# A change to a kernel

A Trainium2 kernel in raw Bass. Each change is traced through the code before it is run; then its result is given, and at the end why.

## The inputs

From the reference program:

~~~python
D_MODEL = 1024
BATCH = 1
SEQ = 512
DEPTH = 2
CHUNK = 64
N_A_LAYERS = DEPTH // 2
N_B_LAYERS = DEPTH - N_A_LAYERS
RWKV_HEAD = 64
RWKV_HEADS = D_MODEL // RWKV_HEAD
DECAY_LORA = 64
A_LORA = 64
GATE_LORA = 160
LNX_EPS = 64e-5
DA_HEAD_DIM = 64
DA_HEADS = D_MODEL // (2 * DA_HEAD_DIM)
DA_V_DIM = 2 * DA_HEAD_DIM
ROPE_DIM = DA_HEAD_DIM // 4
ROPE_THETA = 500000.0
Q_BLOCK = 128
SUBLN_EPS = 1e-5
D_FF = ((8 * D_MODEL + 3 * 256 - 1) // (3 * 256)) * 256
NORM_EPS = 1e-6
MIX_WIDTH = D_MODEL
BRANCH = MIX_WIDTH // 2
GLA_HEADS = 4
GLA_DK = BRANCH // 2 // GLA_HEADS
GLA_DV = BRANCH // GLA_HEADS
GLA_RANK = 16
GLA_TAU = 16.0
GLA_CHUNK = 64
SGU_GROUPS = 4
SGU_CHUNK = 128
SGU_CH = BRANCH // SGU_GROUPS
RET_HEADS = 4
RET_DK = BRANCH // 2 // RET_HEADS
RET_DV = BRANCH // RET_HEADS
RET_CHUNK = 128
ROPE_BASE = 10000.0
POOL_WINDOWS = (2, 4, 8, 16)
POOL_CH = BRANCH // len(POOL_WINDOWS)
DN_ALPHA = (2 * DEPTH) ** 0.25
DN_BETA = (8 * DEPTH) ** -0.25
LN_EPS = 1e-5
def setup_inputs(seed=0):
    out = dict(first_inputs(seed))
    for name, value in second_inputs(seed + 1).items():
        if name != "x":
            out[name + "_2"] = value
    return out
def setup_inputs(seed=0):
    import zlib
    import numpy as np
    out = dict(_drawn_inputs(seed))
    spreads = {}
    factors = {'rw_w1': 3.249,
     'rw_w2': 3.244,
     'rw_lnx_w': 3.751,
     'kv_g': 3.315,
     'k_norm_g': 5.156,
     'da_q_norm_g': 4.976,
     'da_lam_q2': 3.169,
     'da_subln_g': 5.336,
     'l0_b_a_2': 8.0,
     'l0_gla_norm_g_2': 3.67,
     'l0_sgu_ln_g_2': 8.0,
     'l0_sgu_ln_b_2': 31.238,
     'l0_b_s_2': 3.28,
     'l1_ret_norm_g_2': 3.806,
     'l1_pool_scale_2': 8.0,
     'l1_ln_b_2': 2.806}
    for name, (base, spread) in spreads.items():
        noise = np.random.default_rng([zlib.crc32(name.encode()), seed]).standard_normal(out[name].shape)
        drawn = base * np.exp(spread * noise) if base else spread * noise
        out[name] = __import__('jax').numpy.asarray(drawn.astype(out[name].dtype))
    for name, factor in factors.items():
        out[name] = (out[name] * factor).astype(out[name].dtype)
    return out
~~~

## The kernel

This version passes the check below. Parts that the changes do not touch are left out, as marked.

~~~python
from contextlib import ExitStack
import numpy as np
import concourse.bass as bass
from concourse import mybir
F32 = mybir.dt.float32
F32R = mybir.dt.float32r
BF16 = mybir.dt.bfloat16
I32 = mybir.dt.int32
ALU = mybir.AluOpType
ACT = mybir.ActivationFunctionType
AX = mybir.AxisListType
P = 128
S = 512
D = 1024
KT = D // P
TT = S // P
F = 2816
FT = F // P
HEADS, HN = 16, 64
CH = 64
NCH = S // CH
LAM_INIT = 0.8 - 0.6 * float(np.exp(-0.3))
ALPHA = 4.0 ** 0.25
EXPW = float(np.exp(-0.5))
POOL_WINDOWS = (2, 4, 8, 16)
HEAD_SLOT = (0, 2, 1, 3)
ROUND = 12582912.0
TWO_PI = (6.28125, 0.0019350051879882812, float(2.0 * np.pi - 6.28125 - 0.0019350051879882812))
LEVELS = (4, 8, 16, 32)
CORE_MASKS = ("incl", "strict", "four_t", "four_n", "eye", "lv2", "lv3", "lv4", "lv5")
CST_PARTS = ("ident", "ones", "blkmean", "allmean", "sel64", "sel128", "rot1", "rot2", "incl", "causal", "blk")
CST = {n: i * P for i, n in enumerate(CST_PARTS)}
MISC = len(CST_PARTS) * P
C_EPS6, C_EPSL, C_EPS5, C_INVF, C_WST, C_CNT = MISC, MISC + 1, MISC + 2, MISC + 3, MISC + 4, MISC + 8
NCST = C_CNT + 4 * 16
LOG_GAMMA = np.log(1.0 - 2.0 ** (-5.0 - np.arange(4)))
GAMMA_CHUNK = [float(np.exp(P * g)) for g in LOG_GAMMA]
# ... lines 38 to 42 left out
    def put(name, m):
        c[:, CST[name]:CST[name] + P] = m
# ... lines 45 to 106 left out
ROWS_A = (("g_mix", 16), ("g_ffn", 16), ("rw_mu", 48), ("rw_w0", 8), ("rw_a0", 8), ("rw_k_k", 8), ("rw_k_a", 8),
          ("rw_r_k", 8), ("rw_lnx_w", 8))
ROWS_B = (("rw_lnx_b", 8), ("kv_g", 8), ("l0_ln_g_2", 8), ("l0_ln_b_2", 8), ("l1_ln_g_2", 8), ("l1_ln_b_2", 8),
          ("l0_b_a_2", 2), ("l0_gla_norm_g_2", 4), ("l0_sgu_ln_g_2", 4), ("l0_sgu_ln_b_2", 4), ("l1_ret_norm_g_2", 4),
          ("l1_pool_scale_2", 4), ("da_subln_g", 1), ("k_norm_g", 1), ("da_q_norm_g", 1))
PV = {}
# ... lines 113 to 117 left out
NROWS_B = sum(n for _, n in ROWS_B)
MU_R, MU_W, MU_K, MU_V, MU_A, MU_G = range(6)
class Plan:
    def __init__(self):
        self.slots = []
        self.steps = []
        self.first = {}
        self.count = {}
        self.first_slot = {}
        self.kstart = [0]
        self.taken = []
        self.last_step_of_slot = {}
        self.n_taken = {"A": 0, "D": 0}
# ... lines 131 to 172 left out
PL = make_plan()
X_LAST = ("k", "v", "r", "g1", "a1", "w1", "o", "gu0", "q", "kv", "ao", "gu1", "ega", "eo", "ogc", "oo")
XV = {n: i for i, n in enumerate(("xk", "xv", "xr", "xg", "xa", "xw", "y", "ffn0", "qin", "kvin", "attn", "ffn1",
                                  "even", "evenmix", "odd", "oddmix"))}
NO_XF = ("attn", "even", "evenmix", "odd", "oddmix")
NORM_AT = (0, 8, 16, 24, 28, 32)
def step_end(s):
    return PL.kstart[s + 1]
def slot_end(n):
    s = PL.last_step_of_slot[n]
    name, at, cnt, ks = PL.steps[s]
    return PL.kstart[s] + min(ks, 8 * (n - at + 1))
def xv_last_k(v, k):
    name = X_LAST[v]
    s = PL.first[name] + PL.count[name] - 1
    return PL.kstart[s] + k + 1
class Jobs:
    def __init__(self):
        self.order = []
        self.info = {}
        self.n = {"A": 0, "D": 0}
        self.before = {}
        self.user = {}
    def add(self, key, banks, eng):
        banks = (banks,) if isinstance(banks, int) else tuple(banks)
        self.n[eng] += 1
        self.info[key] = (banks, eng, len(self.order), self.n[eng])
        self.before[key] = [self.user[b] for b in banks if b in self.user]
        for b in banks:
            self.user[b] = ("job", key)
        self.order.append(key)
    def step(self, name):
        for i in range(PL.count[name]):
            s = PL.first[name] + i
            pair = (2 * (s % 2), 2 * (s % 2) + 1)
            self.before[("step", s)] = [self.user[b] for b in pair if b in self.user]
            for b in pair:
                self.user[b] = ("step", s)
ATT_AT = {9: (("root", 0),), 10: (("inv", 0),)}
# ... lines 212 to 215 left out
EVEN_BESIDE = ("eu", "egb", "ega")
EVEN_AT = {1: (("ks", 0),), 31: (("root", 0),), 32: (("wsT", 0),), 33: (("inv", 0),),
# ... lines 218 to 221 left out
ODD_BESIDE = ("op", "ogd", "ogc")
ODD_AT = {0: (("rt", 0),), 1: (("rt", 1),), 3: (("rt", 2),), 4: (("rt", 3),), 8: (("ks", 0),),
# ... lines 224 to 235 left out
    ODD_AT[29 + _t] = (("rmean", _t),)
    ODD_AT[33 + _t] = (("pool", _t), ("sq", _t))
UNITS = ((0, 0), (1, 1), (0, 1), (1, 0))
NLV = 5
def tt_half(lv, q, r):
    return q ^ r if lv % 2 else q
def tt_slot(lv, q, r):
    return q if lv == 1 else tt_half(lv - 1, q, r)
def core_slots(tt):
    t, c = tt < TT, 2 * (tt - 1)
    mine = {
        "start": [("AtX", tt), ("An", tt), ("At", tt)],
        "Ak": [("Ak", tt)], "AV": [("AV", tt)], "Rb": [("Rb", tt)], "Rk": [("Rk", tt)], "kt": [("kt", tt)],
    }
    for lv in range(1, NLV + 1):
        for kind in "GT":
            mine[f"{kind}{lv}"] = [(kind, tt, lv, 0), (kind, tt, lv, 1)]
    chain = {f"{kind}{i}": [(kind, c + i)] for kind in ("X", "U", "SY", "YS") for i in range(2)}
    out = []
    for name in ("start", "X0", "G1", "U0", "T1", "SY0", "G2", "YS0", "T2", "bt", "G3", "X1", "T3", "U1", "G4", "SY1",
                 "T4", "YS1", "Ak", "G5", "Rb", "T5", "AV", "Rk", "kt"):
        if name == "bt":
            out += [("bt", tt)]
        elif name in chain and tt:
            out += chain[name]
        elif name in mine and t:
            out += mine[name]
    return out
def make_jobs():
    j = Jobs()
    for k in range(KT):
        j.add(("xt", k), 4 + k % 2, "A")
    j.add(("rms", 0), 6, "A")
# ... lines 269 to 273 left out
    for k in range(KT):
        j.add(("kinv", k), 6 + k % 2, "D")
    low, high, third, fourth = (0, 1), (2, 3), (4, 5), (6, 7)
    for tt in range(TT + 1):
        for what, n, *lv in core_slots(tt):
            if what == "AtX":
                j.add(("AtX", n), low, "D")
            elif what == "An":
                j.add(("An", n), high, "D")
            elif what == "At":
                j.add(("At", n), fourth, "D")
            elif what == "G":
                j.add(("G", n, *lv), high if lv[1] else low, "D")
            elif what == "T":
                j.add(("T", n, *lv), high if lv[1] else low, "A")
            elif what == "Ak":
                j.add(("Ak", n), fourth, "D")
            elif what in ("Rb", "Rk"):
                j.add((what, n), third, "D")
            elif what in ("AV", "kt", "bt"):
                j.add((what, n), fourth, "A")
            elif what == "X":
                j.add(("X", n), 4, "D")
            elif what == "U":
                j.add(("U", n), fourth, "A")
            elif what == "YS":
                j.add(("S", n), 4, "D")
                j.add(("Y", n), 5, "A")
    for k in range(KT):
        j.add(("gmean", k), 6 + k % 2, "D")
    j.add(("gvar",), 5, "A")
# ... lines 305 to 333 left out
    def sc(i):
        j.add(("sc", i), (2 * (i % 3), 2 * (i % 3) + 1), "A")
# ... lines 336 to 358 left out
        for what, i in EVEN_AT.get(n, ()):
# ... lines 360 to 381 left out
        for what, i in ODD_AT.get(n, ()):
# ... lines 383 to 402 left out
NDMA = {"g1": 1, "elr": 1}
def raw_count(n):
    return sum(NDMA.get(PL.slots[q][0], 2) for q in range(n % 2, n + 1, 2))
# ... lines 406 to 419 left out
def build(nc, t, out):
    JB = make_jobs()
    ctx = ExitStack()
    with ctx:
        base = (nc.sbuf_base + 31) // 32 * 32
        end = nc.sbuf_usable_end
        top = [base]
        def size(shape, dt):
            n = 2 if dt == BF16 else 4
            for s in shape[1:]:
                n *= s
            return (n + 31) // 32 * 32
        def at(name, shape, dt, offset):
            assert offset + size(shape, dt) <= end, (name, offset + size(shape, dt) - end)
            return nc.alloc_sbuf_tensor_at(name, shape, dt, offset=offset)
        def sb(name, shape, dt=F32):
            r = at(name, shape, dt, top[0])
            top[0] += size(shape, dt)
            return r
        def sem(name):
            return ctx.enter_context(nc.semaphore(name))
        x = sb("x", [P, KT, S])
        xf = sb("xf", [P, 2, S])
        rt = sb("rt", [P, S])
# ... lines 444 to 453 left out
        x_at = top[0]
        X_hi = sb("X_hi", [P, KT, S], F32R)
        X_lo = sb("X_lo", [P, KT, S], F32R)
        arena = top[0]
        def here(offset):
            spot = [offset]
            def alloc(name, shape, dt=F32):
                r = at(name, shape, dt, spot[0])
                spot[0] += size(shape, dt)
                return r
            alloc.spot = spot
            return alloc
        a_ = here(arena)
        xtok = a_("xtok", [P, TT, D])
        prow = [a_("prow0", [P, P]), a_("prow1", [NROWS_B, P])]
        heads_f = a_("heads_f", [16, D])
        lamr = a_("lamr", [1, 256])
        lamp = a_("lamp", [1, 128])
        a_ = here(arena)
        h_sb = a_("h_sb", [P, KT, S + 1])
        kf = a_("kf", [P, KT, S])
        raf = here(a_.spot[0])("raf", [P, 2 * KT, S])
        rf = a_("rf", [P, KT, S])
        af = a_("af", [P, KT, S])
        vt = a_("vt", [P, TT, D])
        sgf = a_("sgf", [P, 2, S])
        keep = a_("keep", [P, S])
        pchunk = a_("pchunk", [P, KT, NCH])
        mid_hi = a_("mid_hi", [P, S], F32R)
        mid_lo = a_("mid_lo", [P, S], F32R)
        midf_at = a_.spot[0]
        midf = a_("midf", [P, S])
        lvl = here(midf_at)("lvl", [P, len(CORE_MASKS), CH])
        xs = here(midf_at + size([P, len(CORE_MASKS), CH], F32))("xs", [P, KT, CH])
        Ti = here(midf_at - 2 * size([P, S], F32))("Ti", [P, 2, 2, 4, CH])
        b_ = here(x_at)
        u0 = b_("u0", [P, KT, S])
        u1 = b_("u1", [P, KT, S])
        b_ = here(x_at + size([P, KT, S], F32))
        btok = b_("btok", [P, D])
        ktok = b_("ktok", [P, D])
        state = [b_(f"state{i}", [P, KT, CH]) for i in range(2)]
        us = b_("us", [P, 2, KT, CH])
        b_ = here(w_at)
        TT2 = [b_(f"TT{i}", [P, 2, 2, 2, 4, CH]) for i in range(2)]
        Gs = b_("Gs", [P, 2, KT, CH])
        Rb = b_("Rb", [P, 2, KT, CH])
        Rk = b_("Rk", [P, 2, KT, CH])
        AV = b_("AV", [P, 2, KT, CH])
        b_ = here(raw_at)
        tmp = b_("tmp", [P, 8, S])
        b_ = here(raw_at)
        At = b_("At", [P, 2, KT, CH])
        Lm = [b_(f"Lm{i}", [P, 2, KT, CH]) for i in range(2)]
        Ak = b_("Ak", [P, 2, KT, CH])
        b_ = here(arena + size([P, KT, S + 1], F32))
        sg_hi = b_("sg_hi", [P, 2, S], F32R)
        sg_lo = b_("sg_lo", [P, 2, S], F32R)
# ... lines 512 to 514 left out
        bon_lo = b_("bon_lo", [16, S], F32R)
        b_ = here(arena + size([P, KT, S + 1], F32) + 2 * size([P, KT, S], F32))
        pt8 = b_("pt8", [P, 8, S])
        a_ = here(arena)
        hb_hi = a_("hb_hi", [P, FT, S], F32R)
        hb_lo = a_("hb_lo", [P, FT, S], F32R)
# ... lines 521 to 565 left out
        PAD = max(POOL_WINDOWS)
# ... lines 567 to 579 left out
        psum = ctx.enter_context(nc.psum_tensor("psum", [P, 8, S], F32))
# ... lines 581 to 591 left out
        job_done = sem("job_done")
        job_a, job_d = sem("job_a"), sem("job_d")
# ... lines 594 to 635 left out
        def bank(i, n=S):
            return psum[:, i, 0:n]
        def job_banks(key):
            return JB.info[key][0]
        def wait_done(eng, key):
            eng.wait_ge(job_done, JB.info[key][2] + 1)
        def wait_job(eng, key):
            _, who, _, n = JB.info[key]
            eng.wait_ge(job_a if who == "A" else job_d, n)
        def wait_step(eng, s):
            who, n = PL.taken[s]
            eng.wait_ge(step_a if who == "A" else step_d, n)
        def wait_product(eng, name):
            wait_step(eng, PL.first[name] + PL.count[name] - 1)
        def wait_banks(eng, key):
            for kind, what in JB.before[key]:
                if kind == "job":
                    wait_job(eng, what)
                else:
                    wait_step(eng, what)
        def step_banks(s):
            return 2 * (s % 2), 2 * (s % 2) + 1
        def pcol(name, i=0, rows=slice(0, P)):
            return pv[rows, PV[name] + i:PV[name] + i + 1]
        def c_(name, n=P, o=0):
            return cst[:, CST[name] + o:CST[name] + o + n]
        def wv(tile):
            return tile[:, :].rearrange("p (k c) -> p k c", k=8)
        def xready(v, k):
            return 8 * v + k + 1
        def xf_count(v, k):
            return 8 * (v - sum(1 for n in NO_XF if XV[n] < v)) + k + 1
        def halves(h):
            return slice(64 * h, 64 * h + 64)
        def blocks(ap):
            return ap.rearrange("p b (k c) -> p (b k) c", c=CH)
        def whole(tile):
            return tile[:, :, :, :].rearrange("p b k c -> p (b k) c")
        def mask(name, n=2 * KT):
            at_ = CORE_MASKS.index(name)
            return lvl[:, at_:at_ + 1, :].to_broadcast([P, n, CH])
        def inverse(lv, g, kind):
            return TT2[lv % 2][:, g, :, kind, :, :]
        def split_k(ap, g):
            return ap.rearrange("p b (k c) -> p b k c", c=CH)[:, :, 4 * g:4 * g + 4, :]
        def square_buffer(i):
            return (xf[:, :, :], pt8[:, 6:8, :], sgate[:, :, :], tq2[:, :, :])[i]
        def hn_pe_count(at, k):
            return at - NORM_AT.index(at) + k + 1
# ... lines 685 to 718 left out
            def fill(n):
                if n >= 2:
                    sp.wait_ge(lo_ready, n - 1)
                for dst, src in weight_src(n):
                    sp.dma_start(dst, src).then_inc(raw_full[n % 2], 16)
            def fill_product(name):
                for i in range(sum(1 for q in PL.slots if q[0] == name)):
                    fill(PL.first_slot[name] + i)
# ... lines 727 to 816 left out
        def _(pool):
            seq = [0]
            def link(ins):
                seq[0] += 1
                ins.then_inc(pool_seq, 1)
                pool.wait_ge(pool_seq, seq[0])
            def low(n, dyn=0):
                pool.wait_ge(hi_ready, n + 1 + dyn)
                parts = list(zip(regions(n, weight_raw[n % 2]), regions(n, w_hi[n % 2]), regions(n, w_lo[n % 2])))
                for i, (r, h, l) in enumerate(parts):
                    ins = pool.tensor_tensor(l, r, h.bitcast(F32), ALU.subtract)
                    if i < len(parts) - 1:
                        link(ins)
                ins.then_inc(lo_ready, 1)
                if len(parts) > 1:
                    pool.wait_ge(lo_ready, n + 1)
            def low_product(name):
                for i in range(sum(1 for q in PL.slots if q[0] == name)):
                    low(PL.first_slot[name] + i)
            def low_ffn(layer):
                n0 = PL.first_slot[f"gu{layer}"]
                with pool.Fori(0, FT // 2) as i:
                    for j in range(2):
                        low(n0 + j, 2 * i)
                n0 = PL.first_slot[f"dn{layer}"]
                with pool.Fori(0, 2) as i:
                    for j in range(6):
                        low(n0 + j, 6 * i)
            for name in ("k", "v", "r", "g1", "a1", "a2"):
                low_product(name)
            for k in range(KT):
                pool.wait_ge(prep_d, 6 * k + 1)
                pool.tensor_tensor(h_sb[:, k, 0:S], u1[:, k, :], h_sb[:, k, 0:S], ALU.subtract).then_inc(prep_p, 1)
                pool.wait_ge(prep_a, 5 * k + 3)
                pool.wait_ge(prep_d, 6 * k + 4)
                pool.tensor_tensor(rf[:, k, :], rf[:, k, :], tmp[:, 4 + k % 2, :], ALU.mult).then_inc(prep_p, 1)
            pool.wait_ge(prep_a, 5 * KT)
            wait_product(pool, "w2")
# ... lines 855 to 858 left out
            for tt in range(TT):
                wait_job(pool, ("AtX", tt))
                for g in range(2):
                    for slot in range(2):
                        part = TT2[1][:, g, slot, 1, :, :]
                        pool.tensor_tensor(part, part, mask("eye", 4), ALU.add).then_inc(f_ready, 1)
                pool.wait_ge(at_copied, tt + 1)
                for lv in range(2, NLV + 1):
# ... lines 867 to 909 left out
        def _(act):
            seq = [0]
            def link(ins):
                seq[0] += 1
                ins.then_inc(act_seq, 1)
                act.wait_ge(act_seq, seq[0])
# ... lines 916 to 929 left out
            def high(n, raw_dyn=0, k_dyn=0):
                act.wait_ge(raw_full[n % 2], 16 * raw_count(n) + raw_dyn)
                if n >= 2:
                    act.wait_ge(kstep, slot_end(n - 2) + k_dyn)
                for r, h in zip(regions(n, weight_raw[n % 2]), regions(n, w_hi[n % 2])):
                    last = act.activation(h, r, ACT.Copy)
                last.then_inc(hi_ready, 1)
            def next_slot(s):
                n = PL.steps[s][1]
                if n + 1 < len(PL.slots) and (s == 0 or PL.steps[s - 1][1] != n):
                    high(n + 1)
            def empty(key, out_, func=ACT.Copy, **kw):
                wait_done(act, key)
                act.activation(out_, bank(job_banks(key)[0]), func, **kw).then_inc(job_a, 1)
            def x_high1(v, k, src=None):
                if src is None:
                    act.wait_ge(xf_ready, xf_count(v, k))
                if v:
                    act.wait_ge(kstep, xv_last_k(v - 1, k))
                act.activation(X_hi[:, k, :], src[:, k, :] if src is not None else xf[:, (8 * v + k) % 2, :],
                               ACT.Copy).then_inc(xhi_ready, 1)
            def x_high(v, src=None):
                for k in range(KT):
                    x_high1(v, k, src)
# ... lines 954 to 987 left out
            def head_scale(src, n, at, key, scale, eps, ready, count, hi):
                for k in range(n):
                    if k >= 2:
                        act.wait_ge(hn_pe, hn_pe_count(at, k - 2))
                    act.activation(xf[:, k % 2, :], src[:, k, 0:S], ACT.Square).then_inc(hn_a, 1)
                wait_done(act, key)
                act.activation(rt[0:16, :], psum[0:16, job_banks(key)[0], :], ACT.Sqrt, bias=cst[0:16, eps:eps + 1],
                               scale=scale).then_inc(job_a, 1)
                act.wait_ge(ready, count)
                act.activation(hi[:, :], rt[0:16, :], ACT.Copy).then_inc(kn_h, 1)
            def layer_norm(n):
# ... lines 999 to 1009 left out
                for k in range(KT):
                    act.wait_ge(ln_g, 8 * n + k + 1)
                    act.activation(x[:, k, :], x[:, k, :], ACT.Identity,
                                   bias=pcol(f"l{n}_ln_b_2", k)).then_inc(ln_b, 1)
                    if n == 0:
                        act.wait_ge(ln_b, k + 1)
                        x_high1(XV["odd"], k, x)
            def odd_angles():
                act.wait_ge(ang_d, 1)
                act.activation(csn[:, 1, :], orw[:, 0, :], ACT.Sin)
                act.activation(csn[:, 0, :], orw[:, 0, :], ACT.Sin, scale=0.5).then_inc(ang_a, 1)
# ... lines 1021 to 1061 left out
            for k in range(KT):
                if k >= 2:
                    act.wait_ge(prep_pe, 2 * (k - 2) + 1)
                act.activation(tmp[:, k % 2, :], kf[:, k, :], ACT.Square, scale=pcol("rw_k_k", k)).then_inc(prep_a, 1)
                act.activation(u0[:, k, :], kf[:, k, :], ACT.Copy, scale=pcol("rw_k_k", k)).then_inc(prep_a, 1)
                act.wait_ge(prep_d, 6 * k + 1)
                if k >= 2:
# ... lines 1069 to 1074 left out
                act.wait_ge(prep_p, 2 * k + 1)
                act.activation(h_sb[:, k, 0:S], h_sb[:, k, 0:S], ACT.Exp, scale=-EXPW).then_inc(prep_a, 1)
            wait_done(act, ("ksq",))
            rn = xf[0:16, 1, :]
# ... lines 1079 to 1084 left out
            for tt in range(TT + 1):
                for what, n, *lv in core_slots(tt):
                    if what == "At":
                        wait_job(act, ("At", n))
                        if n:
                            act.wait_ge(level_ready, (NLV - 1) * n)
                        act.activation(whole(At), blocks(psum[:, 6:8, :]), ACT.Copy).then_inc(at_copied, 1)
                    elif what == "T":
                        key = ("T", n, *lv)
                        wait_done(act, key)
                        b = job_banks(key)[0]
                        if lv[0] < NLV:
                            act.activation(TT2[(lv[0] + 1) % 2][:, lv[1], :, :, :, :].rearrange("p b t k c -> p (b t k) c"),
                                           blocks(psum[:, b:b + 2, :]), ACT.Copy).then_inc(job_a, 1)
                        else:
                            act.activation(Ti[:, lv[1], :, :, :].rearrange("p b k c -> p b (k c)"),
# ... lines 1101 to 1108 left out
                    elif what == "AV":
# ... lines 1110 to 1113 left out
                        b = job_banks(key)[0]
                        act.activation(whole(AV), blocks(psum[:, b:b + 2, :]), ACT.Copy).then_inc(job_a, 1)
                    elif what == "U":
                        key = ("U", n)
# ... lines 1118 to 1132 left out
            for k in range(KT):
                wait_job(act, ("gmean", k))
                if k >= 2:
                    act.wait_ge(gn_pe, k - 1)
                act.activation(pt8[:, k % 2, :], h_sb[:, k, 1:S + 1], ACT.Square).then_inc(gn_q, 1)
            wait_done(act, ("gvar",))
            act.activation(rn, psum[0:16, 5, :], ACT.Sqrt, bias=cst[0:16, C_EPSL:C_EPSL + 1],
# ... lines 1140 to 1142 left out
            for k in range(KT):
# ... lines 1144 to 1146 left out
                act.activation(pt8[:, 2 + k % 2, :], h_sb[:, k, 1:S + 1], ACT.Identity, bias=pcol("rw_lnx_b", k),
                               scale=pcol("rw_lnx_w", k)).then_inc(gn_aff, 1)
                empty(("bb", k), pt8[:, 4 + k % 2, :])
                if k >= 1:
# ... lines 1151 to 1335 left out
        def _(dve):
            seq = [0]
            def link(ins):
                seq[0] += 1
                ins.then_inc(dve_seq, 1)
                dve.wait_ge(dve_seq, seq[0])
            def x_low1(v, k, src=None):
                dve.wait_ge(xhi_ready, xready(v, k))
                f = src[:, k, :] if src is not None else xf[:, (8 * v + k) % 2, :]
                dve.tensor_tensor(X_lo[:, k, :], f, X_hi[:, k, :].bitcast(F32), ALU.subtract).then_inc(xlo_ready, 1)
            def split(v, produce):
                for k in range(KT):
                    if 8 * v + k >= 2:
                        dve.wait_ge(xlo_ready, 8 * v + k - 1)
                    produce(k, xf[:, (8 * v + k) % 2, :]).then_inc(xf_ready, 1)
                    if k:
                        x_low1(v, k - 1)
                x_low1(v, KT - 1)
            def norm_scale(i):
                wait_job(dve, ("rms", i))
                dve.reciprocal(rt[:, :], rt[:, :]).then_inc(rt_ready, 1)
                dve.wait_ge(rt_ready, i + 1)
# ... lines 1358 to 1371 left out
            def residual(name, steps=range(4)):
                for i in steps:
                    s = PL.first[name] + i
                    dve.wait_ge(kstep, step_end(s))
                    for m in range(2):
                        last = dve.tensor_tensor(x[:, 2 * i + m, :], x[:, 2 * i + m, :], bank(step_banks(s)[m]),
                                                 ALU.add)
                    last.then_inc(step_d, 1)
# ... lines 1380 to 1395 left out
            def new_state(old, new, key):
                b = bank(job_banks(key)[0]).rearrange("p (h c) -> p h c", h=4)
                for half in range(2):
                    own = c_("blk")[:, 64 * half:64 * half + 1]
                    if old is not None:
                        ins = dve.scalar_tensor_tensor(out=new[:, half:4:2, :], in0=b[:, half:4:2, :], scalar=own,
                                                       in1=old[:, half:4:2, :], op0=ALU.mult, op1=ALU.add)
                    else:
                        ins = dve.tensor_scalar(new[:, half:4:2, :], b[:, half:4:2, :], own, None, ALU.mult)
                ins.then_inc(job_d, 1)
            def layer_norm(n):
# ... lines 1407 to 1421 left out
                for k in range(KT):
                    dve.scalar_tensor_tensor(out=x[:, k, :], in0=x[:, k, :], scalar=pcol(f"l{n}_ln_g_2", k),
                                             in1=rt[:, :], op0=ALU.mult, op1=ALU.mult).then_inc(ln_g, 1)
                    if n == 0 and k:
# ... lines 1426 to 1428 left out
            def head_inverse(key, count, hi, lo):
                wait_job(dve, key)
                dve.reciprocal(rt[0:16, :], rt[0:16, :]).then_inc(kn_f, 1)
                dve.wait_ge(kn_h, count)
                dve.tensor_tensor(lo[:, :], rt[0:16, :], hi[:, :].bitcast(F32), ALU.subtract).then_inc(kn_l, 1)
            wait_done(dve, ("xt", KT - 1))
            dve.memset(h_sb[:, :, 0:1], 0.0)
            norm_scale(0)
            wait_job(dve, ("pv",))
            link(dve.tensor_scalar(omu[:, :], pv[:, PV["rw_mu"]:PV["rw_mu"] + 48], -1.0, 1.0, ALU.mult, ALU.add))
            dve.wait_ge(lam_in, 64)
            l4 = lamr[0:1, :].rearrange("p (a b c) -> p a b c", a=2, b=2)
            link(dve.tensor_tensor(lamp[0:1, :].rearrange("p (a c) -> p a c", a=2), l4[:, :, 0, :], l4[:, :, 1, :],
                                   ALU.mult))
            dve.tensor_reduce(col[0:1, 14:16], lamp[0:1, :].rearrange("p (a c) -> p a c", a=2), AX.X,
                              ALU.add).then_inc(lam_row, 1)
            dve.wait_ge(lam_row, 1)
            for k in range(KT):
                ins = dve.scalar_tensor_tensor(out=h_sb[:, k, 1:S + 1], in0=x[:, k, :], scalar=pcol("g_mix", k),
                                               in1=rt[:, :], op0=ALU.mult, op1=ALU.mult)
            link(ins)
            def mixed(mu):
                def produce(k, f):
                    link(dve.tensor_scalar(f, h_sb[:, k, 1:S + 1], omu[:, 8 * mu + k:8 * mu + k + 1], None, ALU.mult))
                    return dve.scalar_tensor_tensor(out=f, in0=h_sb[:, k, 0:S], scalar=pcol("rw_mu", 8 * mu + k),
                                                    in1=f, op0=ALU.mult, op1=ALU.add)
                return produce
            for v, mu in enumerate((MU_K, MU_V, MU_R, MU_G, MU_A, MU_W)):
                split(v, mixed(mu))
            for n, rows in ((1, slice(64, 128)), (2, slice(0, 64))):
                dve.wait_ge(mid_h, n)
                dve.tensor_tensor(mid_lo[rows, :], midf[rows, :], mid_hi[rows, :].bitcast(F32),
                                  ALU.subtract).then_inc(mid_l, 1)
            wait_product(dve, "w2")
            dve.wait_ge(keep_in, 16)
            for k in range(KT):
                dve.tensor_tensor_scan(u1[:, k, :], keep[:, :], h_sb[:, k, 0:S], 0.0, ALU.mult,
                                       ALU.add).then_inc(prep_d, 1)
                dve.tensor_scalar(xf[:, 0, :], af[:, k, :], -1.0, pcol("rw_k_a", k), ALU.add,
                                  ALU.mult).then_inc(prep_d, 1)
                dve.wait_ge(prep_d, 6 * k + 2)
                dve.wait_ge(prep_a, 5 * k + 2)
                dve.scalar_tensor_tensor(out=kf[:, k, :], in0=xf[:, 0, :], scalar=1.0, in1=kf[:, k, :], op0=ALU.add,
                                         op1=ALU.mult).then_inc(prep_d, 1)
                dve.wait_ge(prep_d, 6 * k + 3)
                if k >= 2:
                    dve.wait_ge(prep_pe, 2 * (k - 2) + 2)
                dve.scalar_tensor_tensor(out=tmp[:, 2 + k % 2, :], in0=rf[:, k, :], scalar=pcol("rw_r_k", k),
                                         in1=kf[:, k, :], op0=ALU.mult, op1=ALU.mult).then_inc(prep_d, 1)
                dve.wait_ge(prep_a, 5 * k + 4)
                dve.wait_ge(prep_d, 6 * k + 4)
                dve.tensor_tensor(kf[:, k, :], kf[:, k, :], tmp[:, 6 + k % 2, :], ALU.mult).then_inc(prep_d, 1)
                dve.tensor_tensor(af[:, k, :], af[:, k, :], tmp[:, 6 + k % 2, :], ALU.mult).then_inc(prep_d, 1)
            wait_job(dve, ("ksq",))
# ... lines 1483 to 1498 left out
            for tt in range(TT + 1):
                for what, n, *lv in core_slots(tt):
# ... lines 1501 to 1510 left out
                    elif what == "At":
                        key = ("At", n)
                        wait_done(dve, key)
                        dve.tensor_tensor(whole(Lm[0]), blocks(psum[:, 6:8, :]), mask("four_t"), ALU.mult
                                          ).then_inc(job_d, 1)
                    elif what == "G":
                        key = ("G", n, *lv)
                        wait_done(dve, key)
                        b = job_banks(key)[0]
                        dve.tensor_tensor(Gs[:, :, 4 * lv[1]:4 * lv[1] + 4, :], split_k(psum[:, b:b + 2, :], 0),
                                          lvl[:, None, CORE_MASKS.index("eye"), None, :].to_broadcast([P, 2, 4, CH]),
                                          ALU.add).then_inc(job_d, 1)
                    elif what == "Ak":
                        key = ("Ak", n)
                        wait_done(dve, key)
                        b = job_banks(key)[0]
                        dve.tensor_tensor(whole(Ak), blocks(psum[:, b:b + 2, :]), mask("strict"), ALU.mult
                                          ).then_inc(job_d, 1)
                    elif what in ("Rb", "Rk"):
                        key = (what, n)
                        wait_done(dve, key)
                        b = job_banks(key)[0]
                        dve.tensor_tensor(whole(Rb if what == "Rb" else Rk), blocks(psum[:, b:b + 2, :]), mask("incl"),
                                          ALU.mult).then_inc(job_d, 1)
                    elif what == "X":
                        key = ("X", n)
                        wait_done(dve, key)
                        wait_job(dve, ("AV", n // 2))
                        dve.tensor_tensor(xs[:, :, :], bank(job_banks(key)[0]).rearrange("p (k c) -> p k c", c=CH),
                                          AV[:, n % 2, :, :], ALU.add).then_inc(job_d, 1)
                    elif what == "YS":
                        key = ("S", n)
                        wait_done(dve, ("Y", n))
                        old, new = state[n % 2], state[(n + 1) % 2]
                        dve.tensor_tensor(new[:, :, :], bank(job_banks(key)[0]).rearrange("p (k c) -> p k c", c=CH),
# ... lines 1546 to 1553 left out
            for k in range(KT):
                key = ("gmean", k)
                wait_done(dve, key)
                dve.tensor_tensor(h_sb[:, k, 1:S + 1], h_sb[:, k, 1:S + 1], bank(job_banks(key)[0]),
                                  ALU.subtract).then_inc(job_d, 1)
            wait_job(dve, ("gvar",))
# ... lines 1560 to 1596 left out
            def scaled(name, dst, steps):
                for i in steps:
                    s = PL.first[name] + i
                    dve.wait_ge(kstep, step_end(s))
                    for m in range(2):
                        ins = dve.tensor_tensor(dst[:, 2 * i + m, :], rt[:, :], bank(step_banks(s)[m]), ALU.mult)
                    ins.then_inc(step_d, 1)
# ... lines 1604 to 1627 left out
            def rotate(n_, src, key, k):
                link(dve.tensor_tensor(tq2[:, 0, :], src[:, k, :], rope[:, 0, :], ALU.mult))
                wait_done(dve, key)
                dve.tensor_tensor(tq2[:, 1, :], bank(job_banks(key)[0]), rope[:, 1, :], ALU.mult).then_inc(job_d, 1)
                wait_job(dve, key)
                dve.tensor_tensor(src[:, k, :], tq2[:, 0, :], tq2[:, 1, :], ALU.add).then_inc(hn_rot, 1)
                dve.wait_ge(hn_rot, 8 * n_ + k + 1)
# ... lines 1635 to 1642 left out
            for i in range(-2, n_i):
                if i >= 0:
                    N = P * (i % TT + 1)
# ... lines 1646 to 1653 left out
                if i + 2 < n_i:
                    b = job_banks(("sc", i + 2))[0]
                    N = P * ((i + 2) % TT + 1)
# ... lines 1657 to 1861 left out
        def _(pe):
            order = [0]
            def begin(key):
                assert JB.order[order[0]] == key, (JB.order[order[0]], key)
                order[0] += 1
                wait_banks(pe, key)
                return job_banks(key)[0]
            def three(ps, w, xx, start, stop):
                (wh, wl), (xh, xl) = w, xx
                pe.matmul(ps, wh, xh, start=start, stop=False, skip_group_check=True)
                pe.matmul(ps, wh, xl, start=False, stop=False, skip_group_check=True)
                return pe.matmul(ps, wl, xh, start=False, stop=stop, skip_group_check=True)
            def two(ps, w, xx):
                pe.matmul(ps, w, xx[0], start=True, stop=False, skip_group_check=True)
                return pe.matmul(ps, w, xx[1], start=False, stop=True, skip_group_check=True)
# ... lines 1877 to 1899 left out
            def ffn(layer):
                s0, v = PL.first[f"gu{layer}"], XV[f"ffn{layer}"]
                with pe.Fori(0, FT // 2) as i:
                    for j in range(2):
                        pe.wait_ge(step_d, PL.taken[s0 + j][1] - 2 + 2 * i)
                        features(s0 + j, v if j == 0 else None, dyn=2 * i, check=False)
                s0 = PL.first[f"dn{layer}"]
                with pe.Fori(0, 2) as i:
                    for j in range(2):
                        pe.wait_ge(step_d, PL.taken[s0 + j][1] - 2 + 2 * i)
                        features(s0 + j, None, hb_hi, hb_lo, dyn=6 * i, check=False,
                                 tile_ready=(ff_lo, FT * layer) if j == 0 else None)
# ... lines 1912 to 1928 left out
            def product(name, v, kind=None):
                for i in range(PL.count[name]):
                    (kind or features)(PL.first[name] + i, v if i == 0 else None)
            def norm_sum(i):
                begin(("rms", i))
                for k in range(KT):
                    pe.wait_ge(sq_ready, 8 * i + k + 1)
                    ins = pe.matmul(bank(6), c_("ones"), square_buffer(i)[:, k % 2, :], start=k == 0, stop=k == KT - 1)
                    ins.then_inc(sq_used if k < KT - 1 else job_done, 1)
            def head_sum(key, n, at, sel):
                b = begin(key)
                for k in range(n):
                    pe.wait_ge(hn_a, at + k + 1)
                    pe.matmul(psum[0:16, b, :], c_(sel, 16, 16 * k), xf[:, k % 2, :], start=k == 0,
                              stop=k == n - 1).then_inc(hn_pe if k < n - 1 else job_done, 1)
# ... lines 1944 to 1993 left out
            pe.wait_ge(zero_ready, 1)
            def product64(out, left, right, units=UNITS, ks=range(KT)):
                for k in ks:
                    for q, r in units:
                        ins = pe.matmul(out(q, r, k), left(q, r, k), right(q, r, k), start=True, stop=True,
                                        skip_group_check=True)
                return ins
            def tok(tt, r):
                return slice(P * tt + CH * r, P * tt + CH * r + CH)
            def pairs(key, tt, left, right, half):
                b = begin((key, tt))
                product64(lambda q, r, k: psum[halves(half(q, r)), b + q, CH * k:CH * k + CH],
                          lambda q, r, k: left[halves(q), k, tok(tt, r)],
                          lambda q, r, k: right[halves(q), k, tok(tt, r)]).then_inc(job_done, 1)
            for tt in range(TT + 1):
                for what, n, *lv in core_slots(tt):
                    if what == "AtX":
                        pairs("AtX", n, af, u0, lambda q, r: q ^ r)
                    elif what == "An":
                        pairs("An", n, u0, af, lambda q, r: r)
                    elif what == "At":
                        pairs("At", n, af, u0, lambda q, r: r)
                    elif what == "Ak":
                        pairs("Ak", n, kf, u0, lambda q, r: r)
                    elif what == "Rb":
                        pairs("Rb", n, af, rf, lambda q, r: 1 - r)
                    elif what == "Rk":
                        pairs("Rk", n, kf, rf, lambda q, r: r)
                    elif what == "G":
                        lv, g = lv
                        if lv == 1:
                            wait_job(pe, ("An", n))
                            wait_job(pe, ("At", n))
                        else:
                            pe.wait_ge(level_ready, (NLV - 1) * n + lv - 1)
                            wait_job(pe, ("T", n, lv - 1, g))
                        b = begin(("G", n, lv, g))
                        left, inv = Lm[(lv + 1) % 2], inverse(lv, g, 0)
                        product64(lambda q, r, k: psum[halves(tt_half(lv, q, r)), b + r, CH * k:CH * k + CH],
                                  lambda q, r, k: left[halves(r), q, 4 * g + k, :],
                                  lambda q, r, k: inv[halves(r), tt_slot(lv, q, r), k, :],
                                  ks=range(4)).then_inc(job_done, 1)
                    elif what == "T":
# ... lines 2037 to 2042 left out
                        if lv < NLV:
                            product64(lambda q, r, k: psum[halves(r), b + tt_half(lv, q, r), CH * k:CH * k + CH],
                                      lambda q, r, k: inv[halves(tt_half(lv, q, r)), tt_slot(lv, q, r), k, :],
                                      lambda q, r, k: Gs[halves(tt_half(lv, q, r)), r, 4 * g + k, :], ks=range(4))
                        at_ = 4 if lv < NLV else 0
                        product64(lambda q, r, k: psum[halves(tt_half(lv + 1, q, r)), b + tt_half(lv, q, r),
                                                       CH * (at_ + k):CH * (at_ + k) + CH],
                                  lambda q, r, k: Gs[halves(tt_half(lv, q, r)), r, 4 * g + k, :],
                                  lambda q, r, k: inv[halves(tt_half(lv, q, r)), tt_slot(lv, q, r), k, :],
                                  ks=range(4)).then_inc(job_done, 1)
                    elif what == "AV":
                        wait_job(pe, ("Ak", n))
                        b = begin(("AV", n))
                        product64(lambda q, r, k: psum[halves(q), b + r, CH * k:CH * k + CH],
# ... lines 2057 to 2075 left out
                    elif what == "X":
# ... lines 2077 to 2082 left out
                        def read(q, k):
                            pe.matmul(psum[halves(q), y, CH * k:CH * k + CH], old[halves(q), k, :], rf[halves(q), k, ck],
                                      start=k == 0, stop=False, skip_group_check=True)
                        def give(q, k):
                            return pe.matmul(psum[halves(q), b, CH * k:CH * k + CH], u0[halves(q), k, ck],
                                             old[halves(q), k, :], start=True, stop=True, skip_group_check=True)
                        for k in range(KT):
                            read(0, k)
# ... lines 2091 to 2095 left out
                    elif what == "U":
# ... lines 2097 to 2100 left out
                            if n // 2 + 1 < TT:
                                pe.wait_ge(at_copied, n // 2 + 2)
                        b = begin(("U", n))
                        r = n % 2
                        product64(lambda q, r, k: psum[halves(1 - r), b + q, CH * k:CH * k + CH],
                                  lambda q, r, k: Ti[halves(q), k // 4, tt_slot(NLV + 1, q, r), k % 4, :],
                                  lambda q, r, k: xs[halves(q), k, :], units=((0, r), (1, r))).then_inc(job_done, 1)
                    elif what in ("SY", "YS"):
                        hv, hu = halves(n % 2), halves(1 - n % 2)
                        if what == "SY":
                            wait_job(pe, ("bt", (n + 1) // 2))
                            wait_job(pe, ("kt", n // 2))
                            wait_job(pe, ("Rk", n // 2))
                            wait_job(pe, ("U", n))
                            wait_banks(pe, ("S", n))
                        else:
                            pe.wait_ge(sy_done, n + 1)
                            order[0] += 2
                        st, y = job_banks(("S", n))[0], job_banks(("Y", n))[0]
                        for k in range(KT):
                            for q in range(2):
                                c, ck = slice(CH * (2 * k + q), CH * (2 * k + q) + CH), slice(CH * k, CH * k + CH)
                                v, u = vt[hv, n // 2, c], us[hu, q, k, :]
                                if what == "SY":
                                    pe.matmul(psum[halves(q), y, ck], v, Rk[hv, q, k, :],
                                              start=False, stop=False, skip_group_check=True)
                                    ins = pe.matmul(psum[halves(q), st, ck], btok[hu, c], u,
                                                    start=k == 0, stop=False, skip_group_check=True)
                                else:
                                    pe.matmul(psum[halves(q), st, ck], ktok[hv, c], v,
                                              start=False, stop=True, skip_group_check=True)
                                    ins = pe.matmul(psum[halves(q), y, ck], u, Rb[hu, q, k, :],
                                                    start=False, stop=True, skip_group_check=True)
                        if what == "SY":
# ... lines 2135 to 2137 left out
            def gvar(k):
                if k == 0:
                    wait_banks(pe, ("gvar",))
                pe.wait_ge(gn_q, k + 1)
                pe.matmul(psum[0:16, 5, :], c_("sel64", 16, 16 * k), pt8[:, k % 2, :], start=k == 0,
                          stop=k == KT - 1).then_inc(gn_pe if k < KT - 1 else job_done, 1)
            wait_job(pe, ("Y", NCH - 1))
            for k in range(KT):
                b = begin(("gmean", k))
                pe.matmul(bank(b), c_("blkmean"), h_sb[:, k, 1:S + 1], start=True, stop=True).then_inc(job_done, 1)
                if k:
                    gvar(k - 1)
# ... lines 2150 to 2217 left out
            def scores(i):
                hd, tq = i // TT, i % TT
                b = begin(("sc", i))
                for sub in range(2):
                    rows = slice(64 * sub, 64 * sub + 64)
                    ins = pe.matmul(psum[:, b + sub, 0:P * (tq + 1)], aq[rows, hd, P * tq:P * tq + P],
                                    ak[rows, hd, 0:P * (tq + 1)], start=True, stop=True)
                ins.then_inc(job_done, 1)
# ... lines 2226 to 2284 left out
            def state_update(key, tt, rows, v):
                b = begin(key)
                for h in range(4):
                    ins = pe.matmul(psum[:, b, P * h:P * h + P], kt2[rows, tt % 2, P * (h // 2):P * (h // 2) + P],
                                    v[rows, tt, P * h:P * h + P], start=True, stop=True)
                ins.then_inc(job_done, 1)
            def outputs(key, tt, tok, state_, q, v):
                b = begin(key)
                n = tok.stop - tok.start
                for h in range(4):
                    o = psum[:, b, n * h:n * h + n]
                    pe.matmul(o, state_[:, h, :], q[:, h // 2, P * tt + tok.start:P * tt + tok.stop], start=True,
                              stop=False)
                    at = P * HEAD_SLOT[h]
                    ins = pe.matmul(o, v[:, tt, P * h:P * h + P], sT[:, tt % 2, at + tok.start:at + tok.stop],
                                    start=False, stop=True)
                ins.then_inc(job_done, 1)
# ... lines 2302 to 2357 left out
                def sum_pair(i):
                    wait_step(pe, PL.first[name] + i)
                    for k in (2 * i, 2 * i + 1):
                        ins = pe.matmul(bank(job_banks(("lm", n))[0]), c_("ones"), x[:, k, :], start=k == 0,
                                        stop=k == KT - 1)
                    if i == 3:
                        ins.then_inc(job_done, 1)
# ... lines 2365 to 2434 left out
_INS = ["x", "g_mix", "g_ffn", "rw_mu", "rw_w_r", "rw_w_k",
# ... lines 2436 to 2443 left out
def kernel(**inputs):
# ... lines 2445 to 2450 left out
    for name in _INS:
        a = _np.ascontiguousarray(inputs[name])
        arrays[f"in_{name}"] = a
        t[name] = nc.dram_tensor(f"in_{name}", a.shape, _mybir.dt.from_np(a.dtype), kind="ExternalInput").ap()
    for name, a in host_constants().items():
        arrays[name] = a
        t[name] = nc.dram_tensor(name, a.shape, _mybir.dt.from_np(a.dtype), kind="ExternalInput").ap()
    out = nc.dram_tensor("out_x", (1, S, D), _mybir.dt.float32, kind="ExternalOutput").ap()
# ... lines 2459 to 2461 left out
~~~

## The check

Each version is built for the chip and then run in the instruction-level simulator with its race detector on. The run must end, and the outputs must be finite and agree with the reference within bounds. A version can fail by a data race, a semaphore race, a deadlock, NaN or inf, wrong values, a read of memory that it has not written, or a refusal by the build. The simulator fills memory that was never written with NaN and refuses most reads of bytes that still belong to an earlier tile.

## Change 1, to the kernel above

~~~diff
--- before.py
+++ after.py
@@ -245,7 +245,7 @@
     t, c = tt < TT, 2 * (tt - 1)
     mine = {
         "start": [("AtX", tt), ("An", tt), ("At", tt)],
-        "Ak": [("Ak", tt)], "AV": [("AV", tt)], "Rb": [("Rb", tt)], "Rk": [("Rk", tt)], "kt": [("kt", tt)],
+        "Ak": [("Ak", tt)], "AV": [("AV", tt)], "Rb": [("Rb", tt)], "kt": [("kt", tt)],
     }
     for lv in range(1, NLV + 1):
         for kind in "GT":
@@ -253,7 +253,7 @@
     chain = {f"{kind}{i}": [(kind, c + i)] for kind in ("X", "U", "SY", "YS") for i in range(2)}
     out = []
     for name in ("start", "X0", "G1", "U0", "T1", "SY0", "G2", "YS0", "T2", "bt", "G3", "X1", "T3", "U1", "G4", "SY1",
-                 "T4", "YS1", "Ak", "G5", "Rb", "T5", "AV", "Rk", "kt"):
+                 "T4", "YS1", "Ak", "G5", "Rb", "T5", "AV", "kt"):
         if name == "bt":
             out += [("bt", tt)]
         elif name in chain and tt:
@@ -287,9 +287,9 @@
             elif what == "T":
                 j.add(("T", n, *lv), high if lv[1] else low, "A")
             elif what == "Ak":
-                j.add(("Ak", n), fourth, "D")
-            elif what in ("Rb", "Rk"):
-                j.add((what, n), third, "D")
+                j.add(("Ak", n), third + fourth, "D")
+            elif what == "Rb":
+                j.add(("Rb", n), third, "D")
             elif what in ("AV", "kt", "bt"):
                 j.add((what, n), fourth, "A")
             elif what == "X":
@@ -489,6 +489,9 @@
         b_ = here(x_at)
         u0 = b_("u0", [P, KT, S])
         u1 = b_("u1", [P, KT, S])
+        apart = (arena - x_at + size([P, KT, S + 1], F32) + size([P, KT, S], F32)) // 4
+        lead = 288
+        wide = here(x_at - 4 * lead)("wide", [P, 2, apart])
         b_ = here(x_at + size([P, KT, S], F32))
         btok = b_("btok", [P, D])
         ktok = b_("ktok", [P, D])
@@ -1523,14 +1526,14 @@
                     elif what == "Ak":
                         key = ("Ak", n)
                         wait_done(dve, key)
-                        b = job_banks(key)[0]
-                        dve.tensor_tensor(whole(Ak), blocks(psum[:, b:b + 2, :]), mask("strict"), ALU.mult
-                                          ).then_inc(job_d, 1)
-                    elif what in ("Rb", "Rk"):
+                        both = psum[:, 4:8, :].rearrange("p b (k a c) -> p (b k) a c", a=2, c=CH)
+                        dve.tensor_tensor(whole(Ak), both[:, :, 0, :], mask("strict"), ALU.mult)
+                        dve.tensor_tensor(whole(Rk), both[:, :, 1, :], mask("incl"), ALU.mult).then_inc(job_d, 1)
+                    elif what == "Rb":
                         key = (what, n)
                         wait_done(dve, key)
                         b = job_banks(key)[0]
-                        dve.tensor_tensor(whole(Rb if what == "Rb" else Rk), blocks(psum[:, b:b + 2, :]), mask("incl"),
+                        dve.tensor_tensor(whole(Rb), blocks(psum[:, b:b + 2, :]), mask("incl"),
                                           ALU.mult).then_inc(job_d, 1)
                     elif what == "X":
                         key = ("X", n)
@@ -2014,11 +2017,16 @@
                     elif what == "At":
                         pairs("At", n, af, u0, lambda q, r: r)
                     elif what == "Ak":
-                        pairs("Ak", n, kf, u0, lambda q, r: r)
+                        def beside(q, k, t0):
+                            at_ = lead + S * k + t0
+                            return wide[halves(q), :, at_:at_ + CH]
+                        b = begin(("Ak", n))
+                        product64(lambda q, r, k: psum[halves(r), b + 2 * q + k // 4,
+                                                       P * (k % 4):P * (k % 4) + P].rearrange("p (a c) -> p a c", a=2),
+                                  lambda q, r, k: kf[halves(q), k, tok(n, r)],
+                                  lambda q, r, k: beside(q, k, P * n + CH * r)).then_inc(job_done, 1)
                     elif what == "Rb":
                         pairs("Rb", n, af, rf, lambda q, r: 1 - r)
-                    elif what == "Rk":
-                        pairs("Rk", n, kf, rf, lambda q, r: r)
                     elif what == "G":
                         lv, g = lv
                         if lv == 1:
@@ -2110,7 +2118,7 @@
                         if what == "SY":
                             wait_job(pe, ("bt", (n + 1) // 2))
                             wait_job(pe, ("kt", n // 2))
-                            wait_job(pe, ("Rk", n // 2))
+                            wait_job(pe, ("Ak", n // 2))
                             wait_job(pe, ("U", n))
                             wait_banks(pe, ("S", n))
                         else:
~~~

### Trace

1. The diff, in order.
 - `core_slots`: drops `Rk` from `mine` and from the name order.
 - `make_jobs`: `Ak` takes `third + fourth` = banks (4,5,6,7); `Rb` keeps (4,5); job `Rk` goes.
 - Allocation: `wide` [P, 2, apart] F32 at `x_at - 1152`, aliasing other tensors.
 - DVE: the `Ak` evacuation becomes two instructions, filling `Ak` and `Rk`, with one `job_d` increment; the `Rk` branch goes.
 - PE: `Ak` is a matmul with 128 moving columns taken from `wide`; the `Rk` pairs go.
 - PE `SY`: waits on `("Ak", n // 2)` in place of `("Rk", n // 2)`.

2. Does `wide` hit `u0` and `rf`? `X_hi` and `X_lo` are 8·512·4 = 16384 bytes each, so `arena - x_at` = 32768. `h_sb` is 8·513·4 = 16416, already a multiple of 32. `kf` is 16384 and `rf` follows it, since `raf` is placed by a separate `here`. So `rf` is at x_at + 65568, and `apart` = 65568/4 = 16392. Index (0, 288 + 512k + t0) is byte x_at − 1152 + 1152 + 4(512k + t0), which is `u0[k, t0]`. Index 1 adds 65568 bytes: `rf[k, t0]`. First trip k=0, t0=0 gives columns 288:352; a middle one, k=3, tile 2, r=1, starts at 288+1536+320 = 2144; the last, k=7, t0=448, ends at 4384, below 16392. All are inside the row of each block.

3. Is this operand legal? The partitions come from dim 0 (`halves(q)`), with steps along the partition after it, as the Trainium skill's SBUF page requires. The step of 16392 elements fits 16 signed bits and is half of the row of 32784, so it does not leave the row. The offset −1152 is 36·32, hence aligned. The moving operand is [64, 2, 64], 128 columns against the 512 allowed, both blocks F32.

4. Does `wide` fit? It ends at x_at − 1152 + 131136 = x_at + 129984. The passing code already has, at arena: 16416 + 4·16384 = 81952, `sgf` 4096, `keep` 2048, `pchunk` 256, `mid_hi`/`mid_lo` 4096, total 92448 = `midf_at`; then `lvl` 2304 and `xs` 2048, ending at arena + 96800 = x_at + 129568. `wide` goes 416 bytes further. Some allocations that set `x_at`, and later ones from the arena, are left out, so the margin cannot be formed. Without `lead`, the end would be 131136; the offset takes 1152 off. This stays a small open risk.

5. Does the PSUM layout match the evacuation? PE writes bank 4 + 2q + k//4, columns 128(k%4) to +128, half r. For q=0,k=0: bank 4, columns 0:128. For q=0,k=5: bank 5, 128:256. For q=1,k=7: bank 7, 384:512. DVE reads `"p b (k a c) -> p (b k) a c"`, index 4·b' + k' = 4(2q + k//4) + k%4 = 8q + k, which is the order of `whole(Ak)`, `"p (b k) c"`. Steps 512 and 128 merge, as 4·128 = 512. a=0 is `u0`, a=1 is `rf`. The masks stay `strict` for Ak and `incl` for Rk, shape [P,16,64]. Both old jobs used `half = r` and `kf` on the left, so the partitions agree. Every element is written: 2 q × 2 r × 8 k × 128 columns cover four banks on 128 partitions.

6. Could two row tiles write one bank together? The PSUM page warns that different row tiles on one bank × quadrant collide. q=0 uses only banks 4,5 and q=1 only 6,7. Units sharing q share a row tile and differ in column half. `start=True` clears bits only in the written bank × quadrants, and each product here is a single matmul, so nothing partial is lost within the job.

7. Is any open accumulation in banks 4 or 5 cut by Ak? S uses 4, Y uses 5. The name order has `"SY1", "T4", "YS1", "Ak"`, so both groups close first. `begin(("Ak", n))` calls `wait_banks`, which now yields the last users: S(2tt−1) on 4, Y(2tt−1) on 5, U(2tt−1) or bt on 6 and 7. For tt=1 those are S1, Y1, U1. At tt=0 there is no chain, so `before` holds the pre-core users of 4,5 and bt(0) on 6,7.

8. Can that wait close a cycle? Ak(1) on PE waits for S1 on DVE, which does `wait_done(dve, ("Y", n))`; YS1 is issued before Ak on PE, and DVE handles YS before Ak too. No printed edge goes back from there.

9. Are the following users ordered? Rb takes 4,5 and its `before` is Ak; AV takes 6,7 and also waits for Ak. The next X and Y on banks 4 and 5 find Rb as last user in place of Rk; `before` is computed from the new order. The PE lines at the start of the X branch are left out, so how Y's banks are waited on is unseen there, but `JB.before` feeds it.

10. At copies: ACT also reads banks 6,7 after At. Ak comes after G2, which waits `level_ready`; the pool loop reaches those levels only after `at_copied` ≥ tt+1. That closes it.

11. Is the single `then_inc` enough for two DVE writes? The VectorE queue is strict FIFO, and the second instruction's increment fires on its completion; `residual` relies on the same form. The two write different buffers and neither reads the other's output. Each has one PSUM input. PE's `wait_job(pe, ("Ak", n))` therefore covers both outputs.

12. Is Rk overwritten too early now? Rk(tt−1) is read by SY0 and SY1 of slot round tt, both before Ak(tt) on PE. DVE writes after `wait_done(dve, Ak)`; matmuls complete in order, so SY1's reads are over. For tt=1: SY of chunks 0,1 read Rk(0), then Rk(1) is written. The last, Rk(3), is written in round 3 and read in round 4, where no Ak runs. Old Ak readers, AV(tt−1), precede too. Rk's bytes follow Rb in the `w_at` chain, apart from TT2 and Gs.

13. Is `rf` final by Ak(0)? It was first read by Rb(0), with only G5 between. G4(0) waits `level_ready` ≥ 3, raised by the pool after its `rf` multiplications, and T3/G jobs need DVE work that follows its preparation. Nothing printed writes `rf` between Ak and Rb.

14. Counts: make_jobs, PE, ACT and DVE all iterate the same `core_slots`; the `job_done` index and `job_d` number fall by one per tile on both sides. The `begin` assertion sees the same order. SY(n) waits on Ak(n//2), an earlier DVE job. A reference to `("Rk", ...)` in an unseen line cannot be excluded, but the only printed one was replaced.

15. Weighing: addresses, layout, masks, bank separation and buffer lifetimes all agree. The riskiest access is the PE read through `wide`, closed by `apart` = 16392 equalling the `u0`–`rf` distance; the riskiest reuse is banks 4,5, closed by `begin(("Ak", n))`. What is left is the unseen space margin. The forecast is a pass.

Verdict before the run: it passes the check (chance of passing: 86 in 100).

### Result

The version read memory that it had not written, or went out of bounds.

~~~text
RuntimeError: Attempt to read data for sbuf tensor wide_88 (id: 45) accessed memory that's potentially conflicting with
  - rf_74 (line 434, 
~~~

## Why change 1 failed

Another version passed the same check. Against the failing version (the hunks that bear on the fault; 6 others are left out):

~~~diff
--- before.py
+++ after.py
@@ -489,9 +489,6 @@
         b_ = here(x_at)
         u0 = b_("u0", [P, KT, S])
         u1 = b_("u1", [P, KT, S])
-        apart = (arena - x_at + size([P, KT, S + 1], F32) + size([P, KT, S], F32)) // 4
-        lead = 288
-        wide = here(x_at - 4 * lead)("wide", [P, 2, apart])
         b_ = here(x_at + size([P, KT, S], F32))
         btok = b_("btok", [P, D])
         ktok = b_("ktok", [P, D])
@@ -2017,16 +2015,11 @@
                     elif what == "At":
                         pairs("At", n, af, u0, lambda q, r: r)
                     elif what == "Ak":
-                        def beside(q, k, t0):
-                            at_ = lead + S * k + t0
-                            return wide[halves(q), :, at_:at_ + CH]
-                        b = begin(("Ak", n))
-                        product64(lambda q, r, k: psum[halves(r), b + 2 * q + k // 4,
-                                                       P * (k % 4):P * (k % 4) + P].rearrange("p (a c) -> p a c", a=2),
-                                  lambda q, r, k: kf[halves(q), k, tok(n, r)],
-                                  lambda q, r, k: beside(q, k, P * n + CH * r)).then_inc(job_done, 1)
+                        pairs("Ak", n, kf, u0, lambda q, r: r)
                     elif what == "Rb":
                         pairs("Rb", n, af, rf, lambda q, r: 1 - r)
+                    elif what == "Rk":
+                        pairs("Rk", n, kf, rf, lambda q, r: r)
                     elif what == "G":
                         lv, g = lv
                         if lv == 1:
~~~

The message says that a read of `wide_88` touched bytes conflicting with `rf_74`. `wide = here(x_at - 4 * lead)("wide", [P, 2, apart])` is laid over existing tensors, and its only printed use is the PE operand `wide[halves(q), :, at_:at_ + CH]`. Nothing printed writes under the name `wide`. Block 1 starts `apart` · 4 = 65568 bytes after block 0. With `lead` cancelled it lies on `rf[:, k, t0]`, whose bytes were written as `rf`, for instance by `pool.tensor_tensor(rf[:, k, :], rf[:, k, :], ...)`. The first `("Ak", 0)` matmul is therefore likely the read that is refused; the message is cut, so a conflict with `u0` may also stand in it.

The deciding rule comes from the check and the message: most reads of bytes that still belong to another tensor are refused, even when the address is the intended one, and this matmul operand's was.

The repair drops `wide` and reads `u0` and `rf` under their own names through `pairs("Ak", n, kf, u0, ...)` and `pairs("Rk", n, kf, rf, ...)`. That removes the refused access; no wrong data was being corrected. By the code's arithmetic a chip would fetch the intended values, and the SBUF page of the Trainium skill describes an operand as a start address with steps and counts, with no tensor name. Only the checker objects; not run on a chip.

The trace in hindsight. Step 2 asked "Does `wide` hit `u0` and `rf`?" and took the exact hit as the safe answer. Its arithmetic recounts correctly (16392 elements, 65568 bytes), but that same hit is the fault under this check. Step 3 tested partitions, step, alignment, column count and dtype, but not whose bytes the operand reads. Step 15 then called `wide` the riskiest access, "closed by `apart` = 16392", assuming that a matching address is enough.

No step asked who writes those bytes under the name `wide`. The allocation hunk and the `beside` function, the only printed places of that name, hold no write, and the check states that most reads of bytes that still belong to an earlier tile are refused.

Step 11 leaned partly on `residual` using "the same form"; the sound ground is the strict FIFO queue together with the two separate outputs. Steps 5 to 7 and 12 stand on recount. The space margin left open in step 4 was not what the message reported.

To carry over. When a change adds an overlay tensor so that one operand can span two existing ones, look for a write under the new name before its first read; under this check a correct address does not make the read allowed.
